# A change to a kernel

A Trainium2 kernel in Tile for eight cores. Each change is traced through the code before it is run; then its result is given, and at the end why.

## The inputs

From the reference program:

~~~python
D_MODEL = 1024
BATCH = 1
SEQ = 256
DEPTH = 1
DEC_BATCH = 1
DEC_SEQ = 2048
PAST_LEN = 128
D_MIX = D_MODEL
N_MIXERS = 4
D_BRANCH = D_MIX // N_MIXERS
N_GROUPS = 4
D_GROUP = D_BRANCH // N_GROUPS
POOL_WINDOWS = (2, 4, 8, 16)
CHUNK = 128
GRID_W = 64
NA_KH_MAX = 8
NA_KW = 16
N_IN_SLICES = 11
D_IN = N_IN_SLICES * D_BRANCH
RMS_EPS = 1e-6
LN_EPS = 1e-5
kernel_name = "hybrid_parallel_group_encoder"
_first_inputs = setup_float32
_narrow_inputs = setup_float32
_drawn_inputs = setup_float32
def setup_float32(seed: int = 0) -> dict:
    key = jax.random.key(0)
    ks = jax.random.split(key, 17)
    f32 = jnp.float32
    n = lambda k, s: jax.random.normal(k, s, f32)
    return {
        "x_prompt": n(ks[0], (BATCH, SEQ, D_MODEL)),
        "x_sample": n(ks[1], (DEC_BATCH, DEC_SEQ, D_MODEL)),
        "c_prompt": n(ks[2], (BATCH, D_MODEL)),
        "c_sample": n(ks[3], (DEC_BATCH, D_MODEL)),
        "norm_g": 1.0 + 0.02 * n(ks[4], (DEPTH, D_MODEL)),
        "w_ada": n(ks[5], (DEPTH, D_MODEL, 3 * D_MODEL)) * (0.5 * D_MODEL ** -0.5),
        "b_ada": 0.02 * n(ks[6], (DEPTH, 3 * D_MODEL)),
        "w_in": n(ks[7], (DEPTH, D_MODEL, D_IN)) * D_MODEL ** -0.5,
        "w_out": n(ks[8], (DEPTH, D_MIX, D_MODEL)) * D_MIX ** -0.5,
        "pool_w": n(ks[9], (DEPTH, N_GROUPS, D_GROUP, D_GROUP)) * D_GROUP ** -0.5,
        "pool_scale": 1.0 + 0.02 * n(ks[10], (DEPTH, D_BRANCH)),
        "sgu_norm_g": 1.0 + 0.02 * n(ks[11], (DEPTH, D_BRANCH)),
        "sgu_w": n(ks[12], (DEPTH, N_GROUPS, CHUNK, CHUNK)) * CHUNK ** -0.5,
        "sgu_b": 1.0 + 0.02 * n(ks[13], (DEPTH, N_GROUPS, CHUNK)),
        "fnet_w": n(ks[14], (DEPTH, N_GROUPS, D_GROUP, D_GROUP)) * D_GROUP ** -0.5,
        "na_rpb": 0.1 * n(ks[15], (DEPTH, N_GROUPS, 2 * NA_KH_MAX - 1, 2 * NA_KW - 1)),
        "final_norm_g": 1.0 + 0.02 * n(ks[16], (D_MODEL,)),
    }
def setup_float32(seed=0):
    import zlib
    import numpy as np
    out = dict(_first_inputs(seed))
    spreads = {}
    factors = {'norm_g': 8.0,
     'b_ada': 4.513,
     'pool_scale': 8.0,
     'sgu_norm_g': 8.0,
     'sgu_b': 8.0,
     'na_rpb': 8.0,
     'final_norm_g': 2.864}
    for name, (base, spread) in spreads.items():
        noise = np.random.default_rng([zlib.crc32(name.encode()), seed]).standard_normal(out[name].shape)
        drawn = base * np.exp(spread * noise) if base else spread * noise
        out[name] = __import__('jax').numpy.asarray(drawn.astype(out[name].dtype))
    for name, factor in factors.items():
        out[name] = (out[name] * factor).astype(out[name].dtype)
    return out
def setup_float32(seed=0):
    out = dict(_narrow_inputs(seed))
    wider = {'pool_scale': 4.62,
     'sgu_norm_g': 6.08,
     'sgu_b': 6.27,
     'na_rpb': 7.51,
     'final_norm_g': 3.37}
    for name, times in wider.items():
        mean = out[name].mean()
        out[name] = (mean + times * (out[name] - mean)).astype(out[name].dtype)
    return out
def setup_float32(seed=0):
    import zlib
    import numpy as np
    out = dict(_drawn_inputs(seed))
    spreads = {}
    factors = {}
    for name, (base, spread) in spreads.items():
        noise = np.random.default_rng([zlib.crc32(name.encode()), seed]).standard_normal(out[name].shape)
        drawn = base * np.exp(spread * noise) if base else spread * noise
        out[name] = __import__('jax').numpy.asarray(drawn.astype(out[name].dtype))
    for name, factor in factors.items():
        out[name] = (out[name] * factor).astype(out[name].dtype)
    return out
def setup_inputs():
    return {k: jnp.asarray(v).astype(jnp.bfloat16) for k, v in setup_float32(0).items()}
~~~

## The kernel

This version passes the check below.

~~~python
import numpy as np
import ml_dtypes
from concourse import mybir
import concourse.bass as bass
from concourse.libnrt import PhysicalAddress, get_dma_mask_from_physical, logical_to_physical_core_id
BF = mybir.dt.bfloat16
F32 = mybir.dt.float32
AF = mybir.ActivationFunctionType
ALU = mybir.AluOpType
AX = ("core_a", "core_b", "hbm")
G8 = [list(range(8))]
NEG = -1.0e30
def input_shard_spec():
    return {"w_ada": (None, None, AX), "b_ada": (None, AX)}
def _bf(a):
    return np.ascontiguousarray(np.asarray(a, dtype=np.float64).astype(np.float32)).astype(ml_dtypes.bfloat16)
def _tables():
    t = {}
    t["ident"] = _bf(np.eye(128))
    p = np.arange(128)[:, None, None]
    lt = np.arange(8)[None, :, None]
    l = lt * 128 + p
    par, m = np.meshgrid(np.arange(2), np.arange(128), indexing="ij")
    ct = np.zeros((8, 128, 8, 2, 256))
    for i in range(8):
        k = (256 * i + 2 * m + par).reshape(-1)[None, None, :]
        ang = 2 * np.pi * ((l * k) % 2048) / 2048
        ct[i, :, :, 0] = np.cos(ang)
        ct[i, :, :, 1] = np.sin(ang)
    t["dft"] = _bf(ct)
    pt = np.zeros((8, 128, 2, 2, 32))
    l2 = np.arange(2)[None, :, None] * 128 + np.arange(128)[:, None, None]
    for i in range(8):
        k = (32 * i + np.arange(32))[None, None, :]
        ang = 2 * np.pi * ((l2 * k) % 256) / 256
        pt[i, :, :, 0] = np.cos(ang)
        pt[i, :, :, 1] = np.sin(ang)
    c = np.arange(64)
    C = np.cos(2 * np.pi * np.outer(c, c) / 64)
    Sn = -np.sin(2 * np.pi * np.outer(c, c) / 64)
    bd = np.zeros((128, 2, 128))
    for h in range(2):
        bd[64 * h:64 * h + 64, 0, 64 * h:64 * h + 64] = C
        bd[64 * h:64 * h + 64, 1, 64 * h:64 * h + 64] = Sn
    hm = np.ones((8, 128, 32))
    hm[0, :, 0:8] = 0
    hm[7, :, 8:16] = 0
    hm[0, :, 16:24] = 0
    hm[7, :, 24:32] = 0
    ic = np.zeros((8, 128, 2, 288))
    for i in range(8):
        for g, w in enumerate((2, 4, 8, 16)):
            for L, n, o in ((2048, 256, 0), (256, 32, 256)):
                tt = n * i + np.arange(n)
                lo = np.clip(tt - w // 2, 0, L)
                hi = np.clip(tt - w // 2 + w, 0, L)
                ic[i, 64 * (g % 2):64 * (g % 2) + 64, g // 2, o:o + n] = 1.0 / (hi - lo)
    cm = np.zeros((128, 2, 40))
    for half in range(2):
        cc = 32 * half + 31 - np.arange(32)
        cst = np.clip(cc - 8, 0, 48)
        kc = np.arange(64)
        ok = (kc[None] >= cst[:, None]) & (kc[None] < cst[:, None] + 16)
        mm = np.where(ok, 0.0, NEG)
        cm[:, half] = np.tile(mm[:, (0 if half == 0 else 24):(40 if half == 0 else 64)], (4, 1))
    sel = np.zeros((8, 128, 4))
    sel[:, :, 1] = 1
    sel[:, :, 3] = 1
    sel[0, :, 0], sel[0, :, 1] = 1, 0
    sel[7, :, 2], sel[7, :, 3] = 1, 0
    rep = lambda a: np.broadcast_to(a.reshape(1, 128, -1), (8, 128, a.size // 128))
    t["blob"] = _bf(np.concatenate([hm, sel, rep(cm), rep(bd), ic.reshape(8, 128, -1), pt.reshape(8, 128, -1)], axis=2))
    return t
def kernel(tc, ins, outs):
    nc = tc.nc
    T = {k: nc.inline_tensor(v, name="tab_" + k) for k, v in _tables().items()}
    POOLE = [mybir.EngineType.Pool]
    def popc(m):
        return bin(m).count("1")
    def phys(arm, rank):
        base = arm.logical - arm.logical % 8
        return PhysicalAddress.from_phys(
            logical_to_physical_core_id(base + rank, arm.pa.node_id, trn_type="TRN2"), arm.pa.node_id)
    def send(cc, arm, d, dst, src, sem, local=None):
        t = phys(arm, d)
        m = get_dma_mask_from_physical(arm.pa.phys, t.phys)
        cc.remote_dma(dst, src, remote_sem=sem, pid=t.pnc, routing_id=t.rid, dma_engine_mask=m, local_sem=local)
        return popc(m)
    def expect(arm, plan):
        r = arm.logical % 8
        return sum(popc(get_dma_mask_from_physical(phys(arm, s).phys, arm.pa.phys))
                   for s in range(8) for e in plan(s) if e[0] == r)
    import contextlib
    es = contextlib.ExitStack()
    with es:
        es.enter_context(tc.manual_schedule())
        sb = es.enter_context(tc.sbuf_pool(name="sb", bufs=1))
        wk = es.enter_context(tc.sbuf_pool(name="wk", bufs=2))
        ps = es.enter_context(tc.psum_pool(name="ps", bufs=8))
        def S(name, shape, dt=BF):
            return sb.tile(shape, dt, name=name)
        def P(shape, dt=F32, name="pb"):
            return ps.tile(shape, dt, name=name, tag="bank")
        xe = S("xe", [128, 2, 8, 256])
        wada = xe[:].rearrange("p a b c -> p (a b c)")[:, 0:3072].rearrange("p (k c) -> p k c", k=8)
        cvec = S("cvec", [128, 2, 8])
        xt = S("xt", [128, 3, 1024])
        bada = S("bada", [1, 384])
        wsrc = ins["w_ada"][0].rearrange("(p k) c -> p k c", k=8)
        ident = S("ident", [128, 128])
        rows = S("rows", [12, 128])
        ones = S("ones", [1, 2])
        ssq = S("ssq", [128, 3], F32)
        mhalf = S("mhalf", [128, 1], F32)
        zz = S("zz", [1, 128])
        dmy = S("dmy", [1, 2])
        cth = S("cth", [128, 2, 8])
        csil = S("csil", [128, 2, 8])
        bdw = S("bdw", [128, 2, 2, 128])
        qbd = S("qbd", [128, 2, 9, 4, 32])
        pbias = S("pbias", [128, 4, 64])
        pbufs = [S("pb%d" % i, [128, 8, 64]) for i in range(4)]
        for tl, v in [(ones, 1.0), (mhalf, -0.5), (ssq, 1.0), (zz, 0.0), (qbd, 0.0), (bdw, 0.0), (pbias, NEG)] + [(pb, 0.0) for pb in pbufs]:
            nc.vector.memset(tl[:], v)
        nc.sync.dma_start(out=ident[:], in_=T["ident"][:, :])
        for h in range(2):
            nc.sync.dma_start(out=wada[:, 4 * h:4 * h + 4], in_=wsrc[:, 4 * h:4 * h + 4])
        nc.gpsimd.dma_start(out=cvec[:, 0, :], in_=ins["c_sample"][0].rearrange("(p k) -> p k", k=8))
        nc.gpsimd.dma_start(out=cvec[:, 1, :], in_=ins["c_prompt"][0].rearrange("(p k) -> p k", k=8))
        pidA = nc.scalar.partition_id()
        for t in range(2):
            nc.scalar.dma_start(out=xt[:, t, :], in_=ins["x_sample"][0, bass.ds(pidA * 256 + 128 * t, 128), :])
        nc.scalar.dma_start(out=xt[0:32, 2, :], in_=ins["x_prompt"][0, bass.ds(pidA * 32, 32), :])
        nc.scalar.dma_start(out=xt[32:40, 2, :], in_=ins["x_prompt"][0, bass.ds((pidA * 32 + 248) % 256, 8), :])
        pidP = nc.gpsimd.partition_id()
        nc.gpsimd.dma_start(out=xt[40:48, 2, :], in_=ins["x_prompt"][0, bass.ds((pidP * 32 + 32) % 256, 8), :])
        nc.gpsimd.dma_start(out=xt[48:56, 2, :], in_=ins["x_sample"][0, bass.ds((pidP * 256 + 2040) % 2048, 8), :])
        nc.gpsimd.dma_start(out=xt[56:64, 2, :], in_=ins["x_sample"][0, bass.ds((pidP * 256 + 256) % 2048, 8), :])
        nc.scalar.activation(out=dmy[:], in_=ones[:], func=AF.Gelu_apprx_tanh)
        nc.scalar.activation(out=cth[:], in_=cvec[:], func=AF.Tanh, scale=0.5)
        nc.vector.scalar_tensor_tensor(out=csil[:], in0=cth[:], scalar=1.0, in1=cvec[:], op0=ALU.add, op1=ALU.mult)
        nc.vector.tensor_scalar(out=csil[:], in0=csil[:], scalar1=0.5, scalar2=None, op0=ALU.mult)
        nc.sync.dma_start(out=bada[:], in_=ins["b_ada"][:, :])
        nc.sync.dma_start(out=rows[0:8], in_=ins["norm_g"][0].rearrange("(k p) -> k p", p=128))
        winb = S("winb", [128, 4, 8, 256])
        A_IN, A_G, B_U, B_V, B_G, C_IN, C_G, D_Q, D_K, D_V, D_G = range(11)
        ORDER = (D_V, D_K, C_IN, B_V, D_Q, A_IN, B_U, D_G, B_G, A_G, C_G)
        win = {s: winb[:, i % 4] for i, s in enumerate(ORDER)}
        def load_win(s):
            nc.sync.dma_start(out=win[s], in_=ins["w_in"][0][:, s * 256:(s + 1) * 256].rearrange("(k p) c -> p k c", p=128))
        load_win(D_V)
        nc.sync.dma_start(out=rows[8:10], in_=ins["pool_scale"][0].rearrange("(k p) -> k p", p=128))
        nc.sync.dma_start(out=rows[10:12], in_=ins["sgu_norm_g"][0].rearrange("(k p) -> k p", p=128))
        scr = nc.dram_tensor("rpb_scr", [1, 2048], BF)
        nc.gpsimd.dma_start(out=scr[0:1, 64:1924], in_=ins["na_rpb"].rearrange("o h a b -> o (h a b)"))
        pad = scr[0:1, 0:1]
        nc.gpsimd.dma_start(out=bass.AP(tensor=pad.tensor, offset=pad.offset, ap=[[2048, 1], [1924, 2], [1, 64]]), in_=zz[0:1, :].rearrange("o (a b) -> o a b", a=2))
        blob = S("blob", [128, 1076])
        pidS = nc.sync.partition_id()
        nc.sync.dma_start(out=blob[:], in_=T["blob"][bass.ds(pidS, 1)].rearrange("o p c -> (o p) c"))
        hmask = blob[:, 0:32]
        cmask = blob[:, 36:116].rearrange("p (h c) -> p h c", h=2)
        cs64 = blob[:, 116:372].rearrange("p (f c) -> p f c", f=2)
        icnt = blob[:, 372:948].rearrange("p (a c) -> p a c", a=2)
        dftp = blob[:, 948:1076].rearrange("p (l f c) -> p l f c", l=2, f=2)
        sel = S("sel", [128, 4], F32)
        btab = S("btab", [128, 2, 15, 40])
        rtab = S("rtab", [128, 15, 48])
        mod_s = S("mod_s", [128, 3, 2], F32)
        modl = S("modl", [128, 8, 6], F32)
        landx = S("landx", [128, 8, 512])
        vE = S("vE", [128, 6, 256])
        kT = [S("kT%d" % ct, [128, 12, 64]) for ct in range(2)]
        landkp = S("landkp", [128, 8, 64])
        landpp = S("landpp", [128, 2, 768])
        kp = S("kp", [128, 2, 32])
        gx = S("gx", [128, 2, 256])
        pp = S("pp", [32, 3, 256])
        halo = [ap for tl in (kT[0], kT[1]) for ap in (tl[:, 0:4, :], tl[:, 8:12, :])] + [vE[:, 0:2, :], vE[:, 4:6, :]]
        def plan_m(r):
            return [((r + j) % 8, modl[:, r, :], mod_s[:].rearrange("p t i -> p (t i)")) for j in range(8)]
        def plan_kv(r):
            out = []
            for d in range(8):
                prv = d - 1 if d else 1
                nxt = d + 1 if d < 7 else 6
                for src_rank, s0 in ((prv, 0), (nxt, 8)):
                    if src_rank == r:
                        for ct in range(2):
                            out.append((d, kT[ct][:, s0:s0 + 4, :], kT[ct][:, 4:8, :]))
                        out.append((d, vE[:, s0 // 2:s0 // 2 + 2, :], vE[:, 2:4, :]))
            for j in range(8):
                out.append(((r + j) % 8, landkp[:, r, :], kp[:].rearrange("p a b -> p (a b)")))
            return out
        def plan_x(r):
            return [((r + j) % 8, landx[:, r, :], gx[:].rearrange("p t c -> p (t c)")) for j in range(8)]
        def plan_p(r):
            return [((r + j) % 8, landpp[32 * (r % 4):32 * (r % 4) + 32, r // 4, :], pp[:].rearrange("p a b -> p (a b)")) for j in range(8)]
        ces = es.enter_context(contextlib.ExitStack())
        coll = ces.enter_context(tc.collective(replica_groups=G8, shared_outs=[modl[:], landx[:], landkp[:], landpp[:]] + halo, sems=5))
        def exchange(plan, sem, acq):
            for arm in tc.SwitchCoreId(POOLE, n=128):
                r = arm.logical % 8
                sent[arm.logical] = sent.get(arm.logical, 0) + sum(send(coll, arm, d, dst, src, sem, coll.sems[4]) for d, dst, src in plan(r))
                coll.wait_inc(sem, expect(arm, plan), acquire=acq)
        mps = P([128, 3, 2])
        for t in range(3):
            for k in range(8):
                nc.tensor.matmul(mps[:, t, :], wada[:, k, t * 128:(t + 1) * 128], csil[:, :, k], start=(k == 0), stop=False)
            nc.tensor.matmul(mps[:, t, :], bada[0:1, t * 128:(t + 1) * 128], ones[:], start=False, stop=True)
        junk = S("junk", [128, 1024])
        junk2 = S("junk2", [128, 1024])
        rstd = S("rstd", [128, 3], F32)
        xn = S("xn", [128, 3, 1024])
        NTOK = (128, 128, 64)
        cps = P([128, 16], BF)
        nc.tensor.transpose(cps[:, 0:8], rows[0:8], ident[0:8, 0:8])
        cols = S("cols", [128, 16], F32)
        def rstd_a(t):
            nc.vector.tensor_scalar(out=rstd[:, t:t + 1], in0=ssq[:, t:t + 1], scalar1=1.0 / 1024, scalar2=1e-6, op0=ALU.mult, op1=ALU.add)
        def rstd_b(t):
            nc.gpsimd.tensor_tensor(out=rstd[:, t:t + 1], in0=rstd[:, t:t + 1], in1=mhalf[:], op=ALU.pow)
        def f_xn(t):
            n = NTOK[t]
            nc.vector.tensor_scalar(out=xn[0:n, t], in0=xt[0:n, t], scalar1=rstd[0:n, t:t + 1], scalar2=None, op0=ALU.mult)
        nc.scalar.activation(out=junk[:], in_=xt[:, 1], func=AF.Square, accum_out=ssq[:, 1:2])
        nc.vector.tensor_tensor_reduce(out=junk2[:], in0=xt[:, 0], in1=xt[:, 0], scale=1.0, scalar=0.0, op0=ALU.mult, op1=ALU.add, accum_out=ssq[:, 0:1])
        nc.scalar.activation(out=junk[0:64], in_=xt[0:64, 2], func=AF.Square, accum_out=ssq[0:64, 2:3])
        nc.vector.tensor_copy(out=mod_s[:], in_=mps[:])
        rstd_a(0)
        for s in ORDER[1:4]:
            nc.vector.tensor_copy(out=win[s][0:1, 0, 0:1], in_=mod_s[0:1, 2, 0:1])
            load_win(s)
        sent = {}
        exchange(plan_m, coll.sems[0], [modl[:]])
        modv = modl[:].rearrange("p r (t i) -> p (r t) i", i=2)
        warm = P([128, 512])
        tpA = [P([128, 4, 256], BF), P([128, 4, 256], BF)]
        tpB = P([128, 8, 64], BF)
        rstd_a(1)
        for t in range(2):
            rstd_b(t)
            f_xn(t)
        nc.vector.tensor_copy(out=cols[:, 0:8], in_=cps[:, 0:8])
        rstd_a(2)
        rstd_b(2)
        def f_tp(t):
            n = NTOK[t]
            for k in range(8):
                dst = tpA[k // 4][:, k % 4, t * 128:(t + 1) * 128] if t < 2 else tpB[:, k, :]
                nc.tensor.transpose(dst, xn[0:n, t, k * 128:(k + 1) * 128], ident[0:n, 0:n])
        f_tp(0)
        f_tp(1)
        for i in range(2):
            nc.tensor.matmul(warm[:], ident[:], qbd[:].rearrange("p a b c d -> p (a b c d)")[:, 0:512], start=True, stop=True)
        for h in range(4):
            src = scr[0:1, 0:1]
            src = bass.AP(tensor=src.tensor, offset=src.offset + 64 - 24 + 465 * h, ap=[[1, 32], [31, 15], [1, 48]])
            nc.scalar.dma_start(out=rtab[32 * h:32 * h + 32], in_=src)
        amul = S("amul", [128, 8, 2], F32)
        nc.vector.scalar_tensor_tensor(out=amul[:], in0=modv[:, 8:16, :], scalar=1.0,
                                       in1=cols[:, 0:8].rearrange("p (k o) -> p k o", o=1).broadcast_to([128, 8, 2]),
                                       op0=ALU.add, op1=ALU.mult)
        hT = S("hT", [128, 8, 320])
        sguw = S("sguw", [128, 4, 128])
        bB = S("bB", [128, 2, 128])
        for k in (0, 4, 1, 5, 2, 6, 3, 7):
            if k == 2:
                f_xn(2)
                f_tp(2)
            src = tpA[k // 4][:, k % 4, :]
            if k < 4:
                nc.vector.tensor_scalar(out=hT[:, k, 0:256], in0=src, scalar1=amul[:, k, 0:1], scalar2=modv[:, k, 0:1], op0=ALU.mult, op1=ALU.add)
            else:
                nc.scalar.activation(out=hT[:, k, 0:256], in_=src, func=AF.Identity, scale=amul[:, k, 0:1], bias=modv[:, k, 0:1])
        for lo, hi, idx in ((256, 304, 1), (304, 320, 0)):
            n = hi - lo
            nc.vector.tensor_tensor(out=hT[:, :, lo:hi], in0=tpB[:, :, lo - 256:hi - 256], in1=amul[:, :, idx:idx + 1].broadcast_to([128, 8, n]), op=ALU.mult)
            nc.vector.tensor_tensor(out=hT[:, :, lo:hi], in0=hT[:, :, lo:hi], in1=modv[:, 0:8, idx:idx + 1].broadcast_to([128, 8, n]), op=ALU.add)
        gb = S("gb", [128, 8, 2])
        nc.vector.tensor_scalar(out=gb[:], in0=modv[:, 16:24, :], scalar1=0.5, scalar2=None, op0=ALU.mult)
        bias = S("bias", [128, 4, 2, 8, 40])
        def proj_ch(s, ct, n=288):
            p_ = P([128, 512])
            for k in range(8):
                nc.tensor.matmul(p_[:, 0:n], win[s][:, k, ct * 128:(ct + 1) * 128], hT[:, k, 0:n], start=(k == 0), stop=(k == 7))
            return p_
        def proj_tok(s, t):
            p_ = P([128, 512])
            for k in range(8):
                nc.tensor.matmul(p_[:, 0:256], hT[:, k, t * 128:t * 128 + 128], win[s][:, k, :], start=(k == 0), stop=(k == 7))
            return p_
        prm = P([128, 3, 2, 32])
        def proj_prm(i, s):
            for ct in range(2):
                for k in range(8):
                    nc.tensor.matmul(prm[:, i, ct, :], win[s][:, k, ct * 128:(ct + 1) * 128], hT[:, k, 256:288], start=(k == 0), stop=(k == 7))
        for t in range(2):
            p_ = proj_tok(D_V, t)
            nc.scalar.copy(out=vE[:, 2 + t, :], in_=p_[:, 0:256])
        proj_prm(1, D_V)
        load_win(D_Q)
        for ct in range(2):
            p_ = proj_ch(D_K, ct)
            nc.scalar.copy(out=kT[ct][:, 4:8, :].rearrange("p s c -> p (s c)"), in_=p_[:, 0:256])
            nc.vector.tensor_copy(out=kp[:, ct, :], in_=p_[:, 256:288])
        exchange(plan_kv, coll.sems[1], halo + [landkp[:]])
        load_win(A_IN)
        gBt = S("gBt", [128, 1024])
        gB = gBt[:]
        for hf in range(2):
            gps = P([128, 512])
            for k in range(4):
                nc.tensor.matmul(gps[:, k * 128:(k + 1) * 128], gb[:, 4 * hf + k, 0:1].broadcast_to([128, 128]), ident[:], start=True, stop=True)
            nc.scalar.copy(out=gB[:, hf * 512:(hf + 1) * 512], in_=gps[:])
        wout = S("wout", [128, 8, 1024])
        dft = S("dft", [128, 8, 2, 256])
        fng = S("fng", [128, 1024])
        dsrc = T["dft"][bass.ds(pidS, 1)].rearrange("o p a b c -> (o p) a b c")
        def load_wout(i):
            nc.sync.dma_start(out=wout[:, 2 * i:2 * i + 2], in_=ins["w_out"][0].rearrange("(k p) c -> p k c", p=128)[:, 2 * i:2 * i + 2])
        nc.vector.tensor_copy(out=sel[:], in_=blob[:, 32:36])
        for half in range(2):
            nc.vector.tensor_tensor(out=btab[:, half], in0=rtab[:, :, 8 - 8 * half:48 - 8 * half], in1=cmask[:, half:half + 1, :].broadcast_to([128, 15, 40]), op=ALU.add)
        def f_bias(a):
            nc.vector.tensor_copy(out=bias[:, a], in_=btab[:, :, 3:11, :])
            for lo, hi, d0, c0 in ((0, 4 - a, 11, 0), (8 - a, 8, 3 - a, 2)):
                if hi <= lo:
                    continue
                v = bias[:, a, :, lo:hi, :]
                nc.vector.tensor_scalar(out=v, in0=v, scalar1=sel[:, c0 + 1:c0 + 2], scalar2=None, op0=ALU.mult)
                for half in range(2):
                    nc.vector.scalar_tensor_tensor(out=bias[:, a, half, lo:hi, :], in0=btab[:, half, d0:d0 + hi - lo, :], scalar=sel[:, c0:c0 + 1], in1=bias[:, a, half, lo:hi, :], op0=ALU.mult, op1=ALU.add)
        f_bias(0)
        f_bias(1)
        for t in range(2):
            p_ = proj_tok(C_IN, t)
            nc.scalar.copy(out=gx[:, t, :], in_=p_[:, 0:256])
        exchange(plan_x, coll.sems[2], [landx[:]])
        nc.gpsimd.tensor_copy(out=pbias[:, :, bass.ds((pidP % 2) * 24, 40)], in_=btab[:, bass.ds(pidP % 2, 1), bass.ds(7 - pidP // 2, 4), :].rearrange("p o r c -> p (o r) c"))
        proj_prm(0, C_IN)
        load_win(B_U)
        gv = S("gv", [128, 3, 256], F32)
        for t in range(2):
            p_ = proj_tok(B_V, t)
            nc.scalar.activation(out=gv[:, t], in_=p_[:, 0:256], func=AF.Gelu_apprx_tanh)
        proj_prm(2, B_V)
        load_win(D_G)
        load_wout(0)
        prs = S("prs", [128, 3, 2, 32])
        nc.vector.tensor_copy(out=prs[:], in_=prm[:])
        def f_dq(ct):
            p_ = proj_ch(D_Q, ct)
            for hh in range(2):
                sl = slice(64 * hh, 64 * hh + 64)
                src = p_[sl, 0:288].rearrange("p (t q) -> p t q", q=32)[:, :, ::-1]
                if hh:
                    nc.scalar.mul(out=qbd[sl, ct, :, 2 * ct + hh, :], in_=src, mul=0.125)
                else:
                    nc.vector.tensor_scalar(out=qbd[sl, ct, :, 2 * ct + hh, :], in0=src, scalar1=0.125, scalar2=None, op0=ALU.mult)
        f_dq(0)
        prt = P([32, 3, 2, 128], BF)
        for i in range(3):
            for ct in range(2):
                nc.tensor.transpose(prt[:, i, ct, :], prs[:, i, ct, :], ident[:])
        nc.scalar.activation(out=gv[0:32, 2], in_=prt[:, 2].rearrange("p a b -> p (a b)"), func=AF.Gelu_apprx_tanh)
        nc.vector.tensor_copy(out=pp[:, 0:2, :].rearrange("p a b -> p (a b)"), in_=prt[:, 0:2].rearrange("p a b c -> p (a b c)"))
        vnt = S("vnt", [128, 2, 256])
        mv = S("mv", [128, 3, 2], F32)
        nc.vector.memset(mv[:], 1.0)
        lrs = S("lrs", [128, 3], F32)
        for t in range(3):
            n = 128 if t < 2 else 32
            st = wk.tile([128, 6], F32, name="st")
            nc.vector.bn_stats(out=st[0:n], in_=gv[0:n, t])
            nc.vector.bn_aggr(out=mv[0:n, t], in_=st[0:n])
        nc.vector.tensor_scalar(out=lrs[:], in0=mv[:, :, 1], scalar1=1e-5, scalar2=None, op0=ALU.add)
        nc.gpsimd.tensor_tensor(out=lrs[:], in0=lrs[:], in1=mhalf[:].broadcast_to([128, 3]), op=ALU.pow)
        f_dq(1)
        for t in (2, 0, 1):
            n = 128 if t < 2 else 32
            dst = vnt[:, t, :] if t < 2 else pp[:, 2, :]
            nc.vector.tensor_scalar(out=dst, in0=gv[0:n, t], scalar1=mv[0:n, t, 0:1], scalar2=lrs[0:n, t:t + 1], op0=ALU.subtract, op1=ALU.mult)
        exchange(plan_p, coll.sems[3], [landpp[:]])
        vO = S("vO", [128, 5, 256])
        nc.gpsimd.dma_start(out=vO[0:64], in_=vE[64:128, 0:5, :])
        nc.gpsimd.dma_start(out=vO[64:128], in_=vE[0:64, 1:6, :])
        load_win(B_G)
        nc.sync.dma_start(out=sguw[:], in_=ins["sgu_w"][0].rearrange("h p q -> p h q"))
        abuf = S("abuf", [128, 2, 272])
        abufp = S("abufp", [128, 2, 48])
        for ct in range(2):
            p_ = proj_ch(A_IN, ct, 320)
            nc.scalar.copy(out=abuf[:, ct, 8:264], in_=p_[:, 0:256])
            nc.scalar.copy(out=abufp[:, ct, 8:40], in_=p_[:, 256:288])
            nc.vector.tensor_tensor(out=abufp[:, ct, 0:8], in0=p_[:, 288:296], in1=hmask[:, 0:8], op=ALU.mult)
            nc.vector.tensor_tensor(out=abufp[:, ct, 40:48], in0=p_[:, 296:304], in1=hmask[:, 8:16], op=ALU.mult)
            nc.vector.tensor_tensor(out=abuf[:, ct, 0:8], in0=p_[:, 304:312], in1=hmask[:, 16:24], op=ALU.mult)
            nc.vector.tensor_tensor(out=abuf[:, ct, 264:272], in0=p_[:, 312:320], in1=hmask[:, 24:32], op=ALU.mult)
        load_win(A_G)
        for which, nm in ((0, "pool_w"), (1, "fnet_w")):
            for h in range(2):
                nc.sync.dma_start(out=bdw[64 * h:64 * h + 64, which, :, 64 * h:64 * h + 64],
                                  in_=ins[nm][0].rearrange("(ct h) c d -> h c ct d", h=2)[h])
        for h in range(2):
            srcb = ins["sgu_b"][0, h:h + 1, :]
            nc.sync.dma_start(out=bB[64 * h:64 * h + 64], in_=bass.AP(tensor=srcb.tensor, offset=srcb.offset, ap=[[0, 64], [256, 2], [1, 128]]))
        load_wout(1)
        xpT = S("xpT", [128, 8, 32])
        xpp = P([128, 8, 32], BF)
        for k in range(8):
            nc.tensor.transpose(xpp[:, k, :], xt[0:32, 2, k * 128:(k + 1) * 128], ident[0:32, 0:32])
        nc.scalar.copy(out=xpT[:], in_=xpp[:])
        cps2 = P([128, 16], BF)
        nc.tensor.transpose(cps2[:, 0:12], rows[:], ident[0:12, 0:12])
        nc.vector.tensor_copy(out=cols[:, 8:12], in_=cps2[:, 8:12])
        pscale = cols[:, 8:10]
        f_bias(2)
        sgug = cols[:, 10:12]
        pl = S("pl", [128, 2, 288])
        g_ = nc.gpsimd
        for buf, n, o in ((abuf, 256, 0), (abufp, 32, 256)):
            W = n + 16
            s2 = wk.tile([128, 2, 272], BF, name="s2")
            s4 = wk.tile([128, 2, 272], BF, name="s4")
            s8 = wk.tile([128, 272], BF, name="s8")
            s16 = wk.tile([128, 272], BF, name="s16")
            g_.tensor_tensor(out=s2[:, :, 1:W], in0=buf[:, :, 0:W - 1], in1=buf[:, :, 1:W], op=ALU.add)
            g_.tensor_tensor(out=s4[:, :, 2:W - 1], in0=s2[:, :, 1:W - 2], in1=s2[:, :, 3:W], op=ALU.add)
            g_.tensor_tensor(out=s8[:, 4:W - 3], in0=s4[:, 1, 2:W - 5], in1=s4[:, 1, 6:W - 1], op=ALU.add)
            g_.tensor_tensor(out=s16[:, 8:W - 8], in0=s8[:, 4:W - 12], in1=s8[:, 12:W - 4], op=ALU.add)
            for src, sl, ct in ((s2[0:64, 0], slice(0, 64), 0), (s4[64:128, 0], slice(64, 128), 0), (s8[0:64], slice(0, 64), 1), (s16[64:128], slice(64, 128), 1)):
                g_.tensor_tensor(out=pl[sl, ct, o:o + n], in0=src[:, 8:8 + n], in1=icnt[sl, ct, o:o + n], op=ALU.mult)
            g_.tensor_tensor(out=pl[:, :, o:o + n], in0=pl[:, :, o:o + n], in1=buf[:, :, 8:8 + n], op=ALU.subtract)
        wos = S("wos", [128, 8, 1024])
        for k in range(4):
            g_.tensor_tensor(out=wos[:, k, :], in0=wout[:, k, :], in1=gB, op=ALU.mult)
        def f_wos(k):
            nc.vector.tensor_tensor(out=wos[:, k, :], in0=wout[:, k, :], in1=gB, op=ALU.mult)
        yT = S("yT", [128, 8, 288])
        u = S("u", [128, 2, 288])
        sg = {nm: S("sg_" + nm, [128, 2, 288]) for nm in "abcd"}
        def f_bu(ct):
            p_ = proj_ch(B_U, ct)
            return lambda: nc.scalar.activation(out=u[:, ct, :], in_=p_[:, 0:288], func=AF.Gelu_apprx_tanh)
        def f_gate(s, nm, ct):
            p_ = proj_ch(s, ct)
            def fin_():
                th = wk.tile([128, 288], BF, name="th")
                nc.scalar.activation(out=th[:], in_=p_[:, 0:288], func=AF.Tanh, scale=0.5)
                nc.vector.scalar_tensor_tensor(out=sg[nm][:, ct, :], in0=th[:], scalar=1.0, in1=p_[:, 0:288], op0=ALU.add, op1=ALU.mult)
                if nm == "b" and ct == 1:
                    nc.vector.tensor_tensor(out=u[:], in0=u[:], in1=sg["b"][:], op=ALU.mult)
            return fin_
        for ct in range(2):
            f_bu(ct)()
        load_win(C_G)
        for i in range(2):
            nc.sync.dma_start(out=dft[:, 4 * i:4 * i + 4], in_=dsrc[:, 4 * i:4 * i + 4])
        load_wout(2)
        load_wout(3)
        for k in range(4, 7):
            g_.tensor_tensor(out=wos[:, k, :], in0=wout[:, k, :], in1=gB, op=ALU.mult)
        nc.sync.dma_start(out=fng[:], in_=ins["final_norm_g"][:].rearrange("(o d) -> o d", o=1).broadcast_to([128, 1024]))
        fill = [lambda ct=ct, s=s, nm=nm: f_gate(s, nm, ct) for s, nm in ((D_G, "d"), (B_G, "b"), (A_G, "a"), (C_G, "c")) for ct in range(2)]
        ppb = S("ppb", [128, 4, 64])
        tiles = [None] + [(a, half) for a in range(4) for half in range(2)]
        st_ = {}
        opst = {}
        def att_scores(j):
            if tiles[j] is None:
                s_ps = P([128, 4, 64])
                for ct in range(2):
                    nc.tensor.matmul(s_ps[:], qbd[:, ct, 8].rearrange("p h q -> p (h q)"), landkp[:, :, ct * 32:ct * 32 + 32], start=(ct == 0), stop=(ct == 1))
                bb, W, pb = pbias[:], 256, ppb[:]
            else:
                a, half = tiles[j]
                kc0 = 24 * half
                s_ps = P([128, 8, 40])
                for ct in range(2):
                    nc.tensor.matmul(s_ps[:], qbd[:, ct, 2 * a + half].rearrange("p h q -> p (h q)"), kT[ct][:, a:a + 8, kc0:kc0 + 40], start=(ct == 0), stop=(ct == 1))
                bb, W, pb = bias[:, a, half], 320, pbufs[half * 2 + a % 2][:, :, kc0:kc0 + 40]
            st_[j] = (s_ps, bb, W, pb)
        def att_softmax(j):
            s_ps, bb, W, pb = st_[j]
            sc = wk.tile([128, 320], F32, name="sc")
            nm_ = wk.tile([128, 1], F32, name="nm_")
            fl = lambda ap: ap.rearrange("p r c -> p (r c)")
            nc.vector.tensor_tensor_reduce(out=sc[:, 0:W], in0=fl(s_ps[:]), in1=fl(bb), scale=-1.0, scalar=3.0e38, op0=ALU.add, op1=ALU.min, accum_out=nm_[:])
            sm = wk.tile([128, 1], F32, name="sm")
            nc.scalar.activation(out=pb, in_=sc[:, 0:W].rearrange("p (r c) -> p r c", c=W // (8 if W == 320 else 4)), func=AF.Exp, scale=-1.0, bias=nm_[:], accum_out=sm[:])
            st_[j] = sm
        def att_diag(j):
            sm = st_[j]
            nc.vector.reciprocal(out=sm[:], in_=sm[:])
            dg = wk.tile([128, 128], BF, name="dg")
            nc.vector.tensor_scalar(out=dg[:], in0=ident[:], scalar1=sm[:], scalar2=None, op0=ALU.mult)
            st_[j] = dg
        def att_tr(j):
            dg = st_[j]
            nb = 2 if tiles[j] is None else 4
            if tiles[j] is None:
                pb = ppb
            else:
                a, half = tiles[j]
                pb = pbufs[half * 2 + a % 2]
            pt = P([128, 4, 128])
            for b in range(nb):
                nc.tensor.matmul(pt[:, b, :], pb[:, 2 * b:2 * b + 2, :].rearrange("p r c -> p (r c)"), dg[:], start=True, stop=True)
            pts = wk.tile([128, 4, 128], BF, name="pts")
            nc.scalar.copy(out=pts[:, 0:nb], in_=pt[:, 0:nb])
            st_[j] = pts
        def att_pv(j):
            pts = st_[j]
            if tiles[j] is None:
                ops = P([128, 2, 64])
                for ct in range(2):
                    for b in range(2):
                        nc.tensor.matmul(ops[:, ct, :], landpp[:, b, 256 + ct * 128:384 + ct * 128], pts[:, b, ct * 64:ct * 64 + 64], start=(b == 0), stop=(b == 1))
                for hh in range(2):
                    sl = slice(64 * hh, 64 * hh + 64)
                    nc.vector.tensor_tensor(out=yT[sl, 6:8, 256:288], in0=ops[sl, :, 32 * hh:32 * hh + 32][:, :, ::-1], in1=sg["d"][sl, :, 256:288], op=ALU.mult)
                return
            a, half = tiles[j]
            if half == 0:
                opst[a] = P([128, 2, 2, 64])
            ops = opst[a]
            vv = vE if a % 2 == 0 else vO
            for ct in range(2):
                for b in range(4):
                    nc.tensor.matmul(ops[:, ct, half, :], vv[:, a // 2 + b, ct * 128:(ct + 1) * 128], pts[:, b, ct * 64:ct * 64 + 64], start=(b == 0), stop=(b == 3))
            if a == 3:
                for hh in range(2):
                    sl = slice(64 * hh, 64 * hh + 64)
                    ds = slice(a * 64 + 32 * half, a * 64 + 32 * half + 32)
                    nc.vector.tensor_tensor(out=yT[sl, 6:8, ds], in0=ops[sl, :, half, 32 * hh:32 * hh + 32][:, :, ::-1], in1=sg["d"][sl, :, ds], op=ALU.mult)
            elif half == 1:
                for hh in range(2):
                    sl = slice(64 * hh, 64 * hh + 64)
                    nc.vector.tensor_tensor(out=yT[sl, 6:8, a * 64:a * 64 + 64].rearrange("p c (h q) -> p c h q", q=32), in0=ops[sl, :, :, 32 * hh:32 * hh + 32][:, :, :, ::-1], in1=sg["d"][sl, :, a * 64:a * 64 + 64].rearrange("p c (h q) -> p c h q", q=32), op=ALU.mult)
        lx = landx[:].rearrange("p r (t c) -> p (r t) c", t=2)
        cw = S("cw", [128, 2, 2, 128])
        sc_s = float(1.0 / np.sqrt(2048.0 * 64.0))
        sc_p = float(1.0 / np.sqrt(256.0 * 64.0))
        pq = S("pq", [128, 2, 2, 288])
        def f_fold(i):
            nc.vector.tensor_tensor(out=xe[:, i], in0=lx[:, 0:8, :], in1=lx[:, 8:16, :], op=ALU.subtract if i else ALU.add)
        def f_cw():
            cwps = P([128, 2, 2, 128])
            for f in range(2):
                for ct in range(2):
                    nc.tensor.matmul(cwps[:, f, ct, :], cs64[:, f, :], bdw[:, 1, ct, :], start=True, stop=True)
            nc.scalar.copy(out=cw[:], in_=cwps[:])
        def f_dft(ct, f):
            p_ = P([128, 512])
            for par in range(2):
                for lt in range(8):
                    nc.tensor.matmul(p_[:, par * 128:(par + 1) * 128], xe[:, par, lt, ct * 128:(ct + 1) * 128], dft[:, lt, f, par * 128:(par + 1) * 128], start=(lt == 0), stop=(lt == 7))
            for lt in range(2):
                nc.tensor.matmul(p_[:, 256:288], landpp[:, lt, ct * 128:(ct + 1) * 128], dftp[:, lt, f, :], start=(lt == 0), stop=(lt == 1))
            def fin_():
                nc.scalar.mul(out=pq[:, f, ct, 0:256], in_=p_[:, 0:256], mul=sc_s)
                nc.scalar.mul(out=pq[:, f, ct, 256:288], in_=p_[:, 256:288], mul=sc_p)
            return fin_
        pidV = nc.vector.partition_id()
        swT = S("swT", [128, 4, 128])
        swTp = S("swTp", [128, 4, 32])
        bBp = S("bBp", [128, 2, 32])
        landvn = S("landvn", [128, 256])
        def f_sgu0():
            swps = P([128, 4, 128], BF)
            for h in range(4):
                nc.tensor.transpose(swps[:, h, :], sguw[:, h, :], ident[:])
            nc.scalar.copy(out=swT[:], in_=swps[:])
            nc.vector.tensor_copy(out=swTp[:], in_=swT[:, :, bass.ds((pidV % 4) * 32, 32)])
            nc.vector.tensor_copy(out=bBp[:], in_=bB[:, :, bass.ds((pidV % 4) * 32, 32)])
            nc.vector.tensor_copy(out=landvn[:], in_=landpp[:, bass.ds(pidV // 4, 1), 512:768].rearrange("p o c -> p (o c)"))
        def f_sgu(ct):
            p_ = P([128, 2, 256])
            q_ = P([128, 64])
            for t in range(2):
                nc.tensor.matmul(p_[:, t, :], vnt[:, t, ct * 128:(ct + 1) * 128], swT[:, 2 * ct:2 * ct + 2, :], start=True, stop=True)
            nc.tensor.matmul(q_[:], landvn[:, ct * 128:(ct + 1) * 128], swTp[:, 2 * ct:2 * ct + 2, :], start=True, stop=True)
            def fin_():
                for hh in range(2):
                    sl = slice(64 * hh, 64 * hh + 64)
                    nc.vector.scalar_tensor_tensor(out=yT[sl, 2 + ct, 0:256].rearrange("p (t q) -> p t q", t=2), in0=p_[sl, :, hh * 128:hh * 128 + 128], scalar=sgug[sl, ct:ct + 1], in1=bB[sl, ct:ct + 1, :].broadcast_to([64, 2, 128]), op0=ALU.mult, op1=ALU.add)
                    nc.vector.scalar_tensor_tensor(out=yT[sl, 2 + ct, 256:288], in0=q_[sl, hh * 32:hh * 32 + 32], scalar=sgug[sl, ct:ct + 1], in1=bBp[sl, ct, :], op0=ALU.mult, op1=ALU.add)
                nc.vector.tensor_tensor(out=yT[:, 2 + ct, :], in0=yT[:, 2 + ct, :], in1=u[:, ct, :], op=ALU.mult)
            return fin_
        def f_poolproj():
            for ct in range(2):
                p_ = P([128, 512])
                nc.tensor.matmul(p_[:, 0:288], bdw[:, 0, ct, :], pl[:, ct, :], start=True, stop=True)
                nc.vector.scalar_tensor_tensor(out=yT[:, ct, :], in0=p_[:, 0:288], scalar=pscale[:, ct:ct + 1], in1=sg["a"][:, ct, :], op0=ALU.mult, op1=ALU.mult)
        def f_fz():
            for ct in range(2):
                p_ = P([128, 512])
                for f in range(2):
                    nc.tensor.matmul(p_[:, 0:288], cw[:, f, ct, :], pq[:, f, ct, :], start=(f == 0), stop=(f == 1))
                nc.vector.tensor_tensor(out=yT[:, 4 + ct, 0:256].rearrange("p (m r) -> p r m", r=2), in0=p_[:, 0:256].rearrange("p (r m) -> p r m", r=2), in1=sg["c"][:, ct, 0:256].rearrange("p (m r) -> p r m", r=2), op=ALU.mult)
                nc.vector.tensor_tensor(out=yT[:, 4 + ct, 256:288], in0=p_[:, 256:288], in1=sg["c"][:, ct, 256:288], op=ALU.mult)
        fin0 = winb[:].rearrange("p a b c -> p (a b c)").rearrange("p (r d) -> p r d", r=8)
        finA = xe[:].rearrange("p a b c -> p (a b c)").rearrange("p (r d) -> p r d", r=4)
        finB = dft[:].rearrange("p a b c -> p (a b c)").rearrange("p (r d) -> p r d", r=4)
        def fin(t, rows, r0, r1):
            if t == 0:
                return fin0[rows, r0:r1, :]
            return finA[rows, r0:r1, :] if r0 < 4 else finB[rows, r0 - 4:r1 - 4, :]
        finp = hT[:].rearrange("p a b -> p (a b)")[:, 0:2048].rearrange("p (t d) -> p t d", t=2)
        fo = [fin0[:, 0, :], finA[:, 0, :], xn[:, 2]]
        LEFT, RIGHT, FULL = slice(0, 512), slice(512, 1024), slice(0, 1024)
        KO = (0, 1, 2, 3, 4, 5, 6, 7)
        nfs = [0]
        def new_fs():
            nfs[0] += 1
            return S("fs%d" % nfs[0], [128, 4], F32)
        def sq_act(fs, c, src, rows):
            nc.scalar.activation(out=junk[rows, c * 512:(c + 1) * 512], in_=src[rows], func=AF.Square, scale=1.0 / 32, accum_out=fs[rows, c:c + 1])
        def norm_p(fs, rows):
            nc.vector.tensor_scalar(out=fs[rows, 2:3], in0=fs[rows, 0:1], scalar1=fs[rows, 1:2], scalar2=1e-6, op0=ALU.add, op1=ALU.add)
            nc.gpsimd.tensor_tensor(out=fs[rows, 3:4], in0=fs[rows, 2:3], in1=mhalf[rows], op=ALU.pow)
        def norm_b(fs, t, halves, rows, cc_=(0, 1)):
            for c in cc_:
                cs = slice(c * 512, (c + 1) * 512)
                nc.vector.scalar_tensor_tensor(out=fo[t][rows, cs], in0=halves[c][rows], scalar=fs[rows, 3:4], in1=fng[rows, cs], op0=ALU.mult, op1=ALU.mult)
        halves = [[], []]
        def f_out(t, c, k0, k1, rows=None):
            cs = slice(c * 512, (c + 1) * 512)
            if k0 == 0:
                halves[t].append(P([128, 512])[:])
                nc.tensor.matmul(halves[t][c], ident[:], xt[:, t, cs], start=True, stop=False)
            r = rows or slice(0, 128)
            for k in range(k0, k1):
                nc.tensor.matmul(halves[t][c][r], yT[:, k, t * 128 + r.start:t * 128 + r.stop], wos[:, k, cs], start=False, stop=(k == 7))
        pst = {}
        def f_po():
            po = P([128, 8, 32])
            for j in range(8):
                for q, k in enumerate(KO):
                    nc.tensor.matmul(po[:, j, :], wout[:, k, j * 128:(j + 1) * 128], yT[:, k, 256:288], start=(q == 0), stop=(q == 7))
            rp = S("rp", [128, 8, 32], F32)
            rpb = S("rpb", [128, 8, 32])
            def fin_():
                nc.vector.tensor_tensor(out=rp[:], in0=po[:], in1=gb[:, :, 1:2].broadcast_to([128, 8, 32]), op=ALU.mult)
                nc.vector.tensor_tensor(out=rpb[:], in0=rp[:], in1=xpT[:], op=ALU.add)
            pst["rpb"] = rpb
            return fin_
        def f_po2():
            pot = P([32, 8, 128], BF)
            for j in range(8):
                nc.tensor.transpose(pot[:, j, :], pst["rpb"][:, j, :], ident[:])
            potf = pot[:].rearrange("p a b -> p (a b)")
            pst["pot"] = [potf[:, 0:512], potf[:, 512:1024]]
        def close_first():
            for arm in tc.SwitchCoreId(POOLE, n=128):
                coll.wait_inc(coll.sems[4], sent[arm.logical], acquire_for_writing=[mod_s[:], kp[:], gx[:], pp[:], kT[0][:, 4:8, :], kT[1][:, 4:8, :], vE[:, 2:4, :]], block_collective=True)
            ces.close()
        F = lambda fn, *x: (lambda: fn(*x))
        fl = lambda i: fill[i]
        slots = {
            0: [fl(0), fl(1), fl(2)],
            1: [fl(3), fl(4), f_sgu0],
            2: [fl(5), fl(6), F(f_sgu, 0)],
            3: [fl(7), F(f_dft, 0, 0), F(f_sgu, 1)],
            4: [F(f_dft, 0, 1), F(f_dft, 1, 0), f_cw],
        }
        dve_extra = {0: [F(f_fold, 0)], 1: [F(f_fold, 1)], 2: [F(f_bias, 3)], 4: [F(f_wos, 7)]}
        run = lambda f: f() if f else None
        e3 = None
        for j in range(5):
            f1, f2, f3 = slots[j]
            if j:
                att_tr(j - 1)
            att_scores(j)
            att_softmax(j)
            e1 = run(f1)
            if j:
                att_pv(j - 1)
            e2 = run(f2)
            att_diag(j)
            run(e3)
            run(e1)
            for f in dve_extra.get(j, []):
                f()
            run(e2)
            e3 = run(f3)
        run(e3)
        f_poolproj()
        AL, LO, HI, PR = slice(0, 128), slice(0, 96), slice(96, 128), slice(0, 32)
        PIECES = [(0, AL, LEFT), (0, AL, RIGHT), (1, LO, FULL), (1, HI, FULL)]
        def send_out(piece):
            t, rows, cols = PIECES[piece]
            for arm in tc.SwitchCoreId(POOLE, n=128):
                r = arm.logical % 8
                if r:
                    send(cc, arm, 0, fin(t, rows, r, r + 1)[:, 0, cols], fo[t][rows, cols], cc.sems[1 + 4 * piece + r // 2])
        att_tr(4)
        att_scores(5)
        att_softmax(5)
        e = f_dft(1, 1)
        att_pv(4)
        att_diag(5)
        e()
        close_first()
        cc = es.enter_context(tc.collective(replica_groups=G8, shared_outs=[finp, fin0, finA, finB], sems=17))
        f_out(0, 0, 0, 4)
        f_fz()
        att_tr(5)
        att_scores(6)
        att_softmax(6)
        f_out(0, 0, 4, 8)
        fs0 = new_fs()
        att_pv(5)
        sq_act(fs0, 0, halves[0][0], AL)
        att_diag(6)
        po_fin = f_po()
        f_out(0, 1, 0, 8)
        po_fin()
        sq_act(fs0, 1, halves[0][1], AL)
        norm_p(fs0, AL)
        att_tr(6)
        att_scores(7)
        att_softmax(7)
        norm_b(fs0, 0, halves[0], AL, (0,))
        send_out(0)
        f_po2()
        att_diag(7)
        norm_b(fs0, 0, halves[0], AL, (1,))
        send_out(1)
        fs2 = new_fs()
        for c in range(2):
            sq_act(fs2, c, pst["pot"][c], PR)
        att_pv(6)
        norm_p(fs2, PR)
        f_out(1, 0, 0, 6)
        att_tr(7)
        att_scores(8)
        att_softmax(8)
        f_out(1, 1, 0, 3)
        norm_b(fs2, 2, pst["pot"], PR)
        for arm in tc.SwitchCoreId(POOLE, n=128):
            r = arm.logical % 8
            send(cc, arm, 0, finp[32 * (r % 4):32 * (r % 4) + 32, r // 4, :], fo[2][PR, :], cc.sems[0])
        att_pv(7)
        f_out(1, 1, 3, 6)
        att_diag(8)
        f_out(1, 0, 6, 8, LO)
        att_tr(8)
        f_out(1, 1, 6, 8, LO)
        fsA, fsB = new_fs(), new_fs()
        nc.scalar.copy(out=junk2[LO, LEFT], in_=halves[1][0][LO])
        nc.vector.tensor_copy(out=junk2[LO, RIGHT], in_=halves[1][1][LO])
        nc.scalar.activation(out=junk[LO, LEFT], in_=junk2[LO, LEFT], func=AF.Square, scale=1.0 / 32, accum_out=fsA[LO, 0:1])
        nc.vector.tensor_tensor_reduce(out=junk[LO, RIGHT], in0=junk2[LO, RIGHT], in1=junk2[LO, RIGHT], scale=1.0 / 1024, scalar=0.0, op0=ALU.mult, op1=ALU.add, accum_out=fsA[LO, 1:2])
        att_pv(8)
        norm_p(fsA, LO)
        f_out(1, 0, 6, 8, HI)
        f_out(1, 1, 6, 8, HI)
        for c in range(2):
            sq_act(fsB, c, halves[1][c], HI)
        nc.vector.tensor_scalar(out=junk2[LO], in0=junk2[LO], scalar1=fsA[LO, 3:4], scalar2=None, op0=ALU.mult)
        nc.vector.tensor_tensor(out=fo[1][LO], in0=junk2[LO], in1=fng[LO], op=ALU.mult)
        send_out(2)
        norm_p(fsB, HI)
        nc.scalar.mul(out=junk2[HI, RIGHT], in_=halves[1][1][HI], mul=fsB[HI, 3:4])
        nc.vector.scalar_tensor_tensor(out=fo[1][HI, LEFT], in0=halves[1][0][HI], scalar=fsB[HI, 3:4], in1=fng[HI, LEFT], op0=ALU.mult, op1=ALU.mult)
        nc.vector.tensor_tensor(out=fo[1][HI, RIGHT], in0=junk2[HI, RIGHT], in1=fng[HI, RIGHT], op=ALU.mult)
        send_out(3)
        for arm in tc.SwitchCoreId(POOLE, n=128):
            if arm.logical % 8 == 0:
                pc = lambda s_: popc(get_dma_mask_from_physical(phys(arm, s_).phys, arm.pa.phys))
                cc.wait_inc(cc.sems[0], sum(pc(s_) for s_ in range(8)), acquire=[finp])
                for i, (t, rows, cols) in enumerate(PIECES):
                    for g in range(4):
                        rs = [r for r in (2 * g, 2 * g + 1) if r]
                        cc.wait_inc(cc.sems[1 + 4 * i + g], sum(pc(r) for r in rs), acquire=[fin(t, rows, rs[0], rs[-1] + 1)[:, :, cols]])
        osrc = outs[1][0].rearrange("(r t p) d -> t p r d", r=8, t=2)
        for i, (t, rows, cols) in enumerate(PIECES):
            for g in (0, 2, 3, 1):
                nc.sync.dma_start(cond=(pidS < 1), out=osrc[t, rows, 2 * g:2 * g + 2, cols], in_=fin(t, rows, 2 * g, 2 * g + 2)[:, :, cols])
            if i == 1:
                nc.sync.dma_start(cond=(pidS < 1), out=outs[0][0].rearrange("(t p) d -> p t d", p=128), in_=finp)
~~~

## The check

Each version is built for the chip and then run in the instruction-level simulator with its race detector on. The run must end, and the outputs must be finite and agree with the reference within bounds. A version can fail by a data race, a semaphore race, a deadlock, NaN or inf, wrong values, a read of memory that it has not written, or a refusal by the build. The simulator fills memory that was never written with NaN and refuses most reads of bytes that still belong to an earlier tile. Tile gives a tile its slot at its first write; tiles of one tag take their slots in the order in which the code first writes them, while other ready work may be reordered; a deadlock over slots is found when the kernel is built.

## Change 1, to the kernel above

~~~diff
--- before.py
+++ after.py
@@ -689,12 +689,13 @@
         f_poolproj()
         AL, LO, HI, PR = slice(0, 128), slice(0, 96), slice(96, 128), slice(0, 32)
         PIECES = [(0, AL, LEFT), (0, AL, RIGHT), (1, LO, FULL), (1, HI, FULL)]
+        out_sent = {}
         def send_out(piece):
             t, rows, cols = PIECES[piece]
             for arm in tc.SwitchCoreId(POOLE, n=128):
                 r = arm.logical % 8
                 if r:
-                    send(cc, arm, 0, fin(t, rows, r, r + 1)[:, 0, cols], fo[t][rows, cols], cc.sems[1 + 4 * piece + r // 2])
+                    out_sent[r] = out_sent.get(r, 0) + send(cc, arm, 0, fin(t, rows, r, r + 1)[:, 0, cols], fo[t][rows, cols], cc.sems[1 + 4 * piece + r // 2], cc.sems[17])
         att_tr(4)
         att_scores(5)
         att_softmax(5)
@@ -703,7 +704,7 @@
         att_diag(5)
         e()
         close_first()
-        cc = es.enter_context(tc.collective(replica_groups=G8, shared_outs=[finp, fin0, finA, finB], sems=17))
+        cc = es.enter_context(tc.collective(replica_groups=G8, shared_outs=[finp, fin0, finA, finB], sems=18))
         f_out(0, 0, 0, 4)
         f_fz()
         att_tr(5)
@@ -741,7 +742,7 @@
         norm_b(fs2, 2, pst["pot"], PR)
         for arm in tc.SwitchCoreId(POOLE, n=128):
             r = arm.logical % 8
-            send(cc, arm, 0, finp[32 * (r % 4):32 * (r % 4) + 32, r // 4, :], fo[2][PR, :], cc.sems[0])
+            out_sent[r] = out_sent.get(r, 0) + send(cc, arm, 0, finp[32 * (r % 4):32 * (r % 4) + 32, r // 4, :], fo[2][PR, :], cc.sems[0], cc.sems[17])
         att_pv(7)
         f_out(1, 1, 3, 6)
         att_diag(8)
@@ -768,6 +769,7 @@
         nc.vector.tensor_tensor(out=fo[1][HI, RIGHT], in0=junk2[HI, RIGHT], in1=fng[HI, RIGHT], op=ALU.mult)
         send_out(3)
         for arm in tc.SwitchCoreId(POOLE, n=128):
+            cc.wait_inc(cc.sems[17], out_sent[arm.logical % 8], acquire_for_writing=[fo[2][PR, :]] + ([fo[0], fo[1]] if arm.logical % 8 else []))
             if arm.logical % 8 == 0:
                 pc = lambda s_: popc(get_dma_mask_from_physical(phys(arm, s_).phys, arm.pa.phys))
                 cc.wait_inc(cc.sems[0], sum(pc(s_) for s_ in range(8)), acquire=[finp])
~~~

### Trace

1. Hunks in order.
   - Hunk 1 adds the Python dict `out_sent`. In `send_out`, the sends of the four pieces gain a local semaphore `cc.sems[17]`, and the returned counts are added under key `r`.
   - Hunk 2 raises the second collective from `sems=17` to `sems=18`.
   - Hunk 3 does the same for the prompt send from `fo[2][PR, :]`, on every rank.
   - Hunk 4 adds, in the last Pool switch, `cc.wait_inc(cc.sems[17], out_sent[arm.logical % 8], acquire_for_writing=...)` on every arm, ahead of rank 0's receive waits. No pool tag, PSUM bank or tile shape changes.

2. Semaphore indices. The receive side uses `cc.sems[0]` and `1 + 4 * piece + r // 2`. Piece 0 with r=1 gives 1, piece 1 with r=4 gives 7, and piece 3 with r=7 gives 16. Index 17 is therefore unused by any receive, and `sems=18` provides it. Does the local count mix with a receive count? No: 17 appears only as the `local` argument and in the new wait.

3. Name order. `out_sent` is created before `send_out` is first called, and the prompt send and final wait follow it. Every key 0 to 7 exists at the wait, because the prompt send has no `if r`. For r=0 only that send contributes, which matches the omission of `fo[0]` and `fo[1]` from its acquire list. No KeyError arises.

4. Operands of the acquire list. `fo[0]` is `fin0[:, 0, :]`, `fo[1]` is `finA[:, 0, :]`, and `fo[2][PR, :]` is a slice of `xn[:, 2]`. All are SBUF access patterns that earlier lines wrote through `norm_b` or the last vector instructions, and they are the sources of the sends. `close_first` passes the same kinds of slices.

5. What one send adds. `send` returns `popc(m)`, the number of DMA engines in the mask, and passes `local_sem=local`. In the first collective the final wait on `coll.sems[4]` uses the sum of exactly these returns, so one send raises its local semaphore by `popc(m)`. Call that value p for a send from rank r to rank 0 (it may differ per pair, but is positive).

6. Question: does `out_sent[r]` equal what one core raises? The switch is `tc.SwitchCoreId(POOLE, n=128)`, and its body is traced once per arm. The arms carry `arm.logical`, and `phys` computes `base = arm.logical - arm.logical % 8`, so logical ids extend past 7: 0 to 127, sixteen groups of eight.
   The older accounting is `sent[arm.logical] = sent.get(arm.logical, 0) + ...`, with a read of `sent[arm.logical]`: one entry per arm, growing only across exchanges.

7. By hand for r=1 in the first `send_out(0)`. Arm 1: `out_sent[1]` = 0 + p. Arm 9: `9 % 8` is 1, so it becomes 2p. Middle arm 65: it is the ninth with residue 1, giving 9p. Last arm 121: 16p. After pieces 0 and 1, 32p; after the prompt send, 48p; after pieces 2 and 3, 80p. These figures take p alike in each group; if masks vary, the sum still includes sixteen positive terms per send.

8. What core 1 executes. Only its own arm runs: two piece sends, one prompt send, two more piece sends, so `cc.sems[17]` on that core reaches 5p. The added wait asks for about 80p. Does any other core raise that semaphore? The local semaphore belongs to the sender; remote sends target sems 0 to 16. Nothing supplies the other 75p.
   For rank 0: one prompt send gives p, the key holds 16p, and the wait is equally short. For rank 7 the numbers are as for rank 1.

9. Could the dict be complete only late, so that an early arm gets a smaller number? The wait loop runs after all send loops have been traced, so every arm reads the full sum. Even the first arm sees 80p or 16p.

10. Consequence. The Pool queue of each core stops at this wait. On rank 0 the receive waits stand behind it in the same arm, so `finp` and the pieces are never acquired, and the output DMAs that read them have no release. The Trainium skill's hang page lists an unsatisfiable semaphore wait as a usual cause of a kernel hang.

11. Remaining places. The local completion itself introduces no new reader or writer of data, and the sources are not rewritten after the sends, so no data race is added. The one fault is the modulo key, certain on every schedule since it is a count and not a timing. The forecast is a hang at the wait on `cc.sems[17]`.

Verdict before the run: it deadlocks (chance of passing: 4 in 100).

### Result

The version deadlocked.

~~~text
concourse.bass_interp.DeadlockException: Deadlock detected!
 Core 2 deadlocked waiting for Sem97 (barrier_Pool_Activation_PE_DVE_SP_release), sem=0 is_ge 1 in instruction I-12380
 Core 2 deadlocked waiting for Sem97 (barrier_Pool_Activation_PE_DVE_SP_release), sem=0 is_ge 1 in instruction I-12378
~~~

## Why change 1 failed

Another version passed the same check. Against the failing version:

~~~diff
--- before.py
+++ after.py
@@ -695,7 +695,7 @@
             for arm in tc.SwitchCoreId(POOLE, n=128):
                 r = arm.logical % 8
                 if r:
-                    out_sent[r] = out_sent.get(r, 0) + send(cc, arm, 0, fin(t, rows, r, r + 1)[:, 0, cols], fo[t][rows, cols], cc.sems[1 + 4 * piece + r // 2], cc.sems[17])
+                    out_sent[arm.logical] = out_sent.get(arm.logical, 0) + send(cc, arm, 0, fin(t, rows, r, r + 1)[:, 0, cols], fo[t][rows, cols], cc.sems[1 + 4 * piece + r // 2], cc.sems[17])
         att_tr(4)
         att_scores(5)
         att_softmax(5)
@@ -742,7 +742,7 @@
         norm_b(fs2, 2, pst["pot"], PR)
         for arm in tc.SwitchCoreId(POOLE, n=128):
             r = arm.logical % 8
-            out_sent[r] = out_sent.get(r, 0) + send(cc, arm, 0, finp[32 * (r % 4):32 * (r % 4) + 32, r // 4, :], fo[2][PR, :], cc.sems[0], cc.sems[17])
+            out_sent[arm.logical] = out_sent.get(arm.logical, 0) + send(cc, arm, 0, finp[32 * (r % 4):32 * (r % 4) + 32, r // 4, :], fo[2][PR, :], cc.sems[0], cc.sems[17])
         att_pv(7)
         f_out(1, 1, 3, 6)
         att_diag(8)
@@ -769,7 +769,7 @@
         nc.vector.tensor_tensor(out=fo[1][HI, RIGHT], in0=junk2[HI, RIGHT], in1=fng[HI, RIGHT], op=ALU.mult)
         send_out(3)
         for arm in tc.SwitchCoreId(POOLE, n=128):
-            cc.wait_inc(cc.sems[17], out_sent[arm.logical % 8], acquire_for_writing=[fo[2][PR, :]] + ([fo[0], fo[1]] if arm.logical % 8 else []))
+            cc.wait_inc(cc.sems[17], out_sent[arm.logical], acquire_for_writing=[fo[2][PR, :]] + ([fo[0], fo[1]] if arm.logical % 8 else []))
             if arm.logical % 8 == 0:
                 pc = lambda s_: popc(get_dma_mask_from_physical(phys(arm, s_).phys, arm.pa.phys))
                 cc.wait_inc(cc.sems[0], sum(pc(s_) for s_ in range(8)), acquire=[finp])
~~~

`for arm in tc.SwitchCoreId(POOLE, n=128)` traces its body once per arm, and `r = arm.logical % 8` merges logical ids that share a residue. Under key `r`, `out_sent[r]` therefore adds the sends of sixteen arms, while a core executes only its own arm.

With p engines per send, alike in every group, a core of rank 1 to 7 raises `cc.sems[17]` by 5p, but `cc.wait_inc(cc.sems[17], out_sent[arm.logical % 8], ...)` announces 80p. Rank 0 raises p and announces 16p. No other send uses index 17, so the rest never comes.

The call itself executes nothing. It declares a count, and here the kernel end waits for every declared count. That end wait cannot be met. Core 2's engines are then left at the `barrier_Pool_Activation_PE_DVE_SP_release` barrier with sem=0. The message does not name `cc.sems[17]`, so the link to the barrier is likely. The three changed key lines, which are all that the repair changes, isolate the cause.

Keying by `arm.logical` makes announced and raised counts equal, which is a cure. The passing kernel keyed `sent` by `arm.logical` and gave its output sends no local semaphore.

The deciding rule comes from the code and from how the tool treats a declared count: every count announced in the kernel outside a critical section is waited for, at the latest at the kernel's end. The program was built and its count is unmeetable, so a chip would hang too (not run); the Trainium skill's hang page lists unsatisfiable semaphore waits.

The trace in hindsight. The forecast was right. Steps 6 to 8 decided it: the shared key gives 80p against 5p, and 16p against p on rank 0; both recount correctly for equal masks.

Step 10 is false: "The Pool queue of each core stops at this wait". Without `block_collective=True` the call itself executes nothing and, of the later accesses to the listed buffers, holds only the writes; the kernel end waits.

Also false there: "so `finp` and the pieces are never acquired, and the output DMAs that read them have no release". The output DMAs only read, so this count does not hold them. Nor do rank 0's receive waits stand behind it: they too only declare counts, and the output DMAs wait for the receive counts, not for this one.

Step 11's "hang at the wait on `cc.sems[17]`" holds as a wait for the declared count, not at the call itself. The recount from the code, with the repair that passed, settles that the count is unmeetable; the message alone does not.

To carry over. When a per-core count is accumulated while arms of a core switch are traced, check that its key is as fine as the arms themselves. A key taken modulo the group size sums sends that no single core executes.
